# A change to a kernel

A Trainium2 kernel in raw Bass. Each change is traced through the code before it is run; then its result is given, and at the end why.

## The inputs

From the reference program:

~~~python
D_MODEL = 1024
BATCH = 1
SEQ = 512
DEPTH = 2
GRID_W = 64
CTX_LEN = 256
ROPE_BASE = 10000.0
Q_BLOCK = 128
EPS = 1e-6
MLA_HEADS = D_MODEL // 128
MLA_NOPE = 64
MLA_ROPE = 32
MLA_QK = MLA_NOPE + MLA_ROPE
MLA_V = 64
Q_LORA = 3 * D_MODEL // 8
KV_LORA = D_MODEL // 4
MLA_IN = Q_LORA + KV_LORA + MLA_ROPE
CONV_CH = D_MODEL // 2
CONV_K = 31
EVEN_IN = MLA_IN + 2 * CONV_CH
EVEN_OUT = MLA_HEADS * MLA_V + CONV_CH
RW_N = 64
RW_HEADS = D_MODEL // 128
RW_DIM = RW_HEADS * RW_N
DECAY_LORA = 64
ICLR_LORA = 64
GATE_LORA = 128
SHIFT_K = 3
RW_IN = 3 * RW_DIM + 2 * DECAY_LORA + 2 * ICLR_LORA + GATE_LORA
GN_EPS = 64e-5
NA_HEADS = D_MODEL // 128
NA_DIM = 64
WIN_H = 8
WIN_W = 16
NA_IN = 3 * NA_HEADS * NA_DIM
ODD_IN = RW_IN + NA_IN
ODD_OUT = RW_DIM + NA_HEADS * NA_DIM
N_EXPERTS = 16
D_EXPERT = D_MODEL
EC_FACTOR = 2
N_HEADS = 16
HEAD_DIM = D_MODEL // N_HEADS
HD = N_HEADS * HEAD_DIM
ROT_DIM = HEAD_DIM // 4
ROPE_THETA = 500000.0
N_KV_GROUPS = 2
CMP_LEN = 32
def setup_inputs(seed=0):
    out = dict(first_inputs(seed))
    for name, value in second_inputs(seed + 1).items():
        if name != "x":
            out[name + "_2"] = value
    return out
def setup_inputs(seed=0):
    import zlib
    import numpy as np
    out = dict(_drawn_inputs(seed))
    spreads = {}
    factors = {'norm1_g': 3.21,
     'mla_q_norm': 8.0,
     'mla_kv_norm': 7.194,
     'mla_q_g': 8.0,
     'mla_k_g': 8.0,
     'cv_dw_b': 5.405,
     'cv_ln_g': 4.174,
     'cv_ln_b': 8.0,
     'rw_w2': 4.635,
     'rw_k_k': 4.117,
     'rw_k_a': 3.308,
     'rw_r_k': 2.944,
     'rw_gn_g': 5.622,
     'rw_gn_b': 8.0,
     'na_q_g': 8.0,
     'na_k_g': 8.0,
     'na_rpb': 6.93,
     'a_norm_2': 4.938,
     'a_b_f_2': 2.942,
     'a_q_gain_2': 8.0,
     'a_k_gain_2': 7.623,
     'kv_norm_2': 8.0,
     'kc_pe_2': 8.0,
     'vc_pe_2': 63.198,
     'kc_gain_2': 8.0,
     'ks_gain_2': 8.0,
     'kw_gain_2': 8.0,
     'b_norm_2': 8.0,
     'b_b_gate_2': 49.39,
     'b_q_gain_2': 8.0,
     'f_norm_2': 2.744,
     'f_conv_b_2': 5.716}
    for name, (base, spread) in spreads.items():
        noise = np.random.default_rng([zlib.crc32(name.encode()), seed]).standard_normal(out[name].shape)
        drawn = base * np.exp(spread * noise) if base else spread * noise
        out[name] = __import__('jax').numpy.asarray(drawn.astype(out[name].dtype))
    for name, factor in factors.items():
        out[name] = (out[name] * factor).astype(out[name].dtype)
    return out
~~~

## The kernel

This version passes the check below. Parts that the changes do not touch are left out, as marked.

~~~python
from collections import namedtuple
from contextlib import ExitStack
import concourse.bass as bass
import numpy as np
from concourse import mybir
F32 = mybir.dt.float32
F32R = mybir.dt.float32r
I32 = mybir.dt.int32
ALU = mybir.AluOpType
ACT = mybir.ActivationFunctionType
AX_X = mybir.AxisListType.X
P = 128
D = 1024
KD = D // P
SEQ = 512
# ... lines 16 to 18 left out
NT = LT + CT
TOK = SEQ + CTX
# ... lines 21 to 41 left out
    def sem(self, name):
        s = self.nc.alloc_semaphore(f"{name}_{Stage.turn}", num=self.next)
        self.next += 1
        self.sems.append(s)
        return s
# ... lines 47 to 55 left out
        self.eng, self.sem, self.n = eng, sem, 0
# ... lines 57 to 63 left out
        block = st.block()
        @block.sync
        def _(sp):
            for dst, src in pairs:
                sp.dma_start(dst, src).then_inc(landed, 16)
            if mod is not None:
                mod.load_first(sp)
            sp.wait_ge(landed, 16 * len(pairs))
        @block.scalar
        def _(act):
            for dst, src in ahead:
                act.dma_start(dst, src).then_inc(ahead_landed, 16)
def modulation(nc, cT, padded, select4, ada_w, ada_b, modT, ident, first=(), rest=()):
    W, HK, NL, G = 512, 2, 8, 32
# ... lines 78 to 85 left out
        mod = st.sb("mod", [2, NCH * D])
# ... lines 87 to 102 left out
        block = st.block()
# ... lines 104 to 118 left out
        def _(act):
            act.wait_ge(zeroed, 1)
            act.wait_ge(first_landed, 16 * len(first))
            nc.scalar.activation(padded[:, :, 0:2], cT, ACT.Silu).then_inc(silu_ready, 1)
            for n in range(NCH):
                act.wait_ge(used, STEPS * (n + 1))
                if n >= 2:
                    act.wait_ge(summed, PER * (n - 1))
                nc.scalar.activation(sums[:, n % 2, :], ps[n % 2][:, :], ACT.Copy).then_inc(sums_kept, 1)
# ... lines 128 to 191 left out
    def __init__(self, nc, ctx, mods, groups, before, sums=None, per=4):
        self.nc, self.before, self.mods, self.per = nc, before, mods, per
# ... lines 194 to 307 left out
        block = st.block()
        @block.sync
        def _(sp):
            if first:
                mod.load_first(sp)
            if early is not None:
                early.load_first(sp)
            if mod is not None:
                mod.sync(sp, chunks)
                mod.store(sp, chunks)
# ... lines 318 to 386 left out
        def _(pool):
            for u, (first, count, gain, shift, k) in enumerate(units if shifted else ()):
                pool.wait_ge(kept, u + 1)
                nc.gpsimd.tensor_scalar(lowT[:, k, first * P:(first + count) * P], part[:, u % 4, 0:count * P],
                                        shift[:, k:k + 1], None, ALU.add).then_inc(low_ready, 1)
# ... lines 392 to 422 left out
    before = [sum(len(units(p)) for p in pieces[:c]) for c in range(len(pieces) + 1)]
# ... lines 424 to 437 left out
        block = st.block()
        @block.sync
        def _(sp):
            for c, (job, a, b) in enumerate(pieces):
                if early is not None and c < RING:
                    continue
                if c >= RING:
                    sp.wait_ge(split, c - RING + 1)
                sp.dma_start(land[:, c % RING, :, 0:b - a], wv[:, :, job[1] + a:job[1] + b]).then_inc(landed[c % RING], 16)
            if mod is not None:
                mod.load_first(sp)
        @block.gpsimd
        def _(pool):
            for k in range(len(low_landed)):
                pool.dma_start(hl[:, k, :], low_from[:, k, :]).then_inc(low_landed[k], 16)
            for dst, src in beside:
                pool.dma_start(dst, src).then_inc(beside_done, 16)
            if beside:
                pool.wait_ge(beside_done, 16 * len(beside))
# ... lines 457 to 539 left out
def normed_linear(nc, x, segments, h, w, jobs, ident, heads=(), RING=3, beside=(), early=None, arrived=None, guest=None,
                  conv=None):
    hh, hl = h
    PW, NB, HK, HD = 256, 4, KD // 2, 64
# ... lines 544 to 557 left out
    before = [sum(len(units(p)) for p in pieces[:c]) for c in range(len(pieces) + 1)]
    with Stage(nc) as st:
# ... lines 560 to 587 left out
        block = st.block()
        @block.sync
        def _(sp):
            for c, (job, a, b) in enumerate(pieces):
                if early is not None and c < RING:
                    continue
                if c >= RING:
                    sp.wait_ge(split, c - RING + 1)
                sp.dma_start(land[:, c % RING, :, 0:b - a], wv[:, :, job[1] + a:job[1] + b]).then_inc(landed[c % RING], 16)
                if guest is not None and c == RING - 1:
                    guest.load(sp)
        @block.gpsimd
        def _(pool):
            if conv is not None:
                conv.clear(pool)
# ... lines 603 to 620 left out
        def _(pe):
            def turn_tile(i):
                pe.wait_ge(normed, i + 1)
                for half in range(2):
                    if i >= 2:
                        pe.wait_ge(rows_split if not shifted else moved, 2 * (i - 2) + half + 1)
                    for k in range(HK):
                        kk = half * HK + k
                        mm = nc.tensor.transpose(tp[i % 2 * 2 + half][:, k, :], xn[:, i % 2, kk * P:(kk + 1) * P],
# ... lines 630 to 666 left out
        def _(act):
# ... lines 668 to 685 left out
            def rows_hi_part(i):
# ... lines 687 to 689 left out
                for half in range(2):
# ... lines 691 to 696 left out
                    for k in range(HK):
                        kk = half * HK + k
                        ins = nc.scalar.activation(hh[:, kk, cols], tp[i % 2 * 2 + half][:, k, :], ACT.Copy,
                                                   scale=gain[:, kk:kk + 1])
# ... lines 701 to 737 left out
        def _(dve):
# ... lines 739 to 757 left out
            def rows_lo_part(i):
# ... lines 759 to 761 left out
                for half in range(2):
                    ks = slice(half * HK, (half + 1) * HK)
                    src = tp[i % 2 * 2 + half]
                    if shift is not None:
# ... lines 766 to 768 left out
                        for k in range(HK):
                            kk = half * HK + k
                            ins = nc.vector.tensor_scalar(part[:, half, k, :], src[:, k, :], gain[:, kk:kk + 1],
                                                          shift[:, kk:kk + 1], ALU.mult, ALU.add)
# ... lines 773 to 777 left out
                    for k in range(HK):
                        kk = half * HK + k
                        ins = nc.vector.scalar_tensor_tensor(out=hl[:, kk, cols], in0=src[:, k, :],
                                                             scalar=gain[:, kk:kk + 1], in1=hh[:, kk, cols].bitcast(F32),
# ... lines 782 to 824 left out
            if guest is not None:
                guest.clear(chain)
# ... lines 827 to 872 left out
def product_norm(nc, parts, w, x, early, bufs, gain, nT, ffn, side):
    (oh, ol), (hh, hl) = parts, nT
    wh, wl, xn, row = bufs
    HK, NL, NC = KD // 2, 2, 4
# ... lines 877 to 891 left out
        block = st.block()
        @block.sync
        def _(sp):
            for c in range(NL, NC):
                c0, g = chunks[c]
                sp.wait_ge(split, HK + c - NL)
                sp.dma_start(land[:, c % NL, :, :], wv[g][:, :, c0:c0 + 512]).then_inc(landed[c % NL], 16)
            sp.dma_start(row, gain.partition_broadcast(P)).then_inc(row_landed, 16)
            ffn.early.load_first(sp)
            if side is not None:
                side.load_first(sp)
# ... lines 903 to 1055 left out
        block = st.block()
        @block.sync
        def _(sp):
            if mod is not None:
                mod.sync(sp, pieces)
                mod.store(sp, pieces)
        @block.tensor
        def _(pe):
            if mod is not None:
                mod.tensor(pe, pieces, mod_ps)
        @block.gpsimd
        def _(pool):
            for i, t in enumerate(tiles):
                pool.wait_ge(normed, i + 1)
                nc.gpsimd.tensor_tensor(z[:, t], z[:, t], gain.unsqueeze(1).broadcast_to([P, heads, dim]), ALU.mult) \
                    .then_inc(gained, 1)
            pool.wait_ge(gained, n)
        @block.scalar
        def _(act):
            if pre:
                act.wait_ge(assembled, 1)
            for i, t in enumerate(tiles):
                nc.scalar.activation(sq[:, i], z[:, t], ACT.Square).then_inc(squared, 1)
            act.wait_ge(mean_ready, 1)
            nc.scalar.activation(rt[:, :, :], ss[:, :, :], ACT.Sqrt).then_inc(root_ready, 1)
            if mod is not None:
                mod.scalar(act, pieces, mod_ps)
# ... lines 1083 to 1131 left out
        block = st.block()
        @block.sync
        def _(sp):
            if early is not None and rows is not None:
                early.load_first(sp)
            if rows is not None:
                sp.wait_ge(*rows)
            with nc.allow_non_contiguous_dma("rows to columns"):
                for dst, src in beside:
                    sp.dma_start(dst, src).then_inc(beside_landed, 16)
            if early is not None and rows is None:
                early.load_first(sp)
            if beside:
                sp.wait_ge(beside_landed, 16 * len(beside))
        @block.tensor
        def _(pe):
            for u, (srcs, dst, eng) in enumerate(jobs):
                if u >= 4:
                    pe.wait_ge(kept, u - 3)
                c = 0
                for s in srcs:
                    r, m = s.shape[0], s.shape[1]
                    mm = nc.tensor.transpose(ps[u % 4][0:m, c:c + r], s, ident[0:r, 0:r])
                    c += r
                mm.then_inc(turned, 1)
        @block.scalar
        def _(act):
            for u, (srcs, dst, _) in enumerate(jobs if split else ()):
                act.wait_ge(turned, u + 1)
                m, c = srcs[0].shape[1], sum(s.shape[0] for s in srcs)
                nc.scalar.activation(dst[0], ps[u % 4][0:m, 0:c], ACT.Copy).then_inc(hi_ready, 1)
        @block.vector
        def _(dve):
            for u, (srcs, dst, eng) in enumerate(jobs):
                dve.wait_ge(turned, u + 1)
                m, c = srcs[0].shape[1], sum(s.shape[0] for s in srcs)
                src = ps[u % 4][0:m, 0:c]
                if split:
                    dve.wait_ge(hi_ready, u + 1)
                    nc.vector.tensor_tensor(dst[1], src, dst[0].bitcast(F32), ALU.subtract).then_inc(kept, 1)
                elif eng is None:
                    nc.vector.tensor_copy(dst, src).then_inc(kept, 1)
                else:
                    eng(dst, src).then_inc(kept, 1)
# ... lines 1176 to 1183 left out
        block = st.block()
        @block.sync
        def _(sp):
            for dst, src in ahead:
                sp.dma_start(dst, src).then_inc(ahead_landed, 16)
        @block.gpsimd
        def _(pool):
            for u, (src, _, _) in enumerate(jobs):
                n = src.shape[1]
                if u >= 4:
                    pool.wait_ge(turned, u - 3)
                nc.gpsimd.tensor_copy(dup[u % 4][:, 0:n], src.unsqueeze(2).broadcast_to([P, n, 2, 64])) \
                    .then_inc(doubled, 1)
        @block.tensor
        def _(pe):
            for u, (src, _, _) in enumerate(jobs):
                pe.wait_ge(doubled, u + 1)
                if u >= 4:
                    pe.wait_ge(kept, u - 3)
                for i in range(src.shape[1]):
                    mm = nc.tensor.transpose(ps[u % 4][:, i * P:(i + 1) * P],
                                             dup[u % 4][:, i].rearrange("p y d -> p (y d)"), ident)
                mm.then_inc(turned, 1)
        @block.scalar
        def _(act):
            for u, (src, hi, _) in enumerate(jobs):
                act.wait_ge(turned, u + 1)
                nc.scalar.activation(hi, ps[u % 4][:, 0:src.shape[1] * P], ACT.Copy).then_inc(hi_ready, 1)
        @block.vector
        def _(dve):
            for u, (src, hi, lo) in enumerate(jobs):
                c = src.shape[1] * P
                dve.wait_ge(hi_ready, u + 1)
                if lo is None:
                    nc.vector.tensor_tensor(hi[64:P], ps[u % 4][64:P, 0:c], hi[64:P].bitcast(F32), ALU.subtract) \
                        .then_inc(kept, 1)
                else:
                    nc.vector.tensor_tensor(lo, ps[u % 4][:, 0:c], hi.bitcast(F32), ALU.subtract).then_inc(kept, 1)
# ... lines 1222 to 1266 left out
        block = st.block()
        @block.sync
        def _(sp):
            if early is not None:
                early.load_first(sp)
# ... lines 1272 to 1347 left out
        def _(pool):
            nc.gpsimd.memset(one[:, :], 1.0).then_inc(one_set, 1)
            pool.wait_ge(one_set, 1)
            for i, u in enumerate(units):
                p = pr[:, i % SB, 0:u[1]]
                pool.wait_ge(inv, i + 1)
                gate = one[:, :] if u[4] is None else u[4]
                nc.gpsimd.tensor_scalar(p, p, ri[:, i % SM:i % SM + 1], gate, ALU.mult, ALU.mult).then_inc(normed, 1)
# ... lines 1356 to 1402 left out
def vector_steps(nc, steps):
    with Stage(nc) as st:
        chained = st.sem("chained")
        block = st.block()
        @block.vector
        def _(dve):
            steps(Chain(dve, chained))
# ... lines 1410 to 1420 left out
        for _ in range(min(n, self.left())):
# ... lines 1422 to 1435 left out
class ConvBeside:
# ... lines 1437 to 1440 left out
    def enter(self, st):
        self.cleared, self.gated = st.sem("padding_cleared"), st.sem("gates_ready")
    def clear(self, pool):
        self.nc.gpsimd.memset(self.hp, 0.0).then_inc(self.cleared, 1)
# ... lines 1445 to 1450 left out
    def keep_gate(self, f0):
        def keep(ps, chain, f, r):
            if f0 + f == 0 and r[0] == 0:
                chain.eng.wait_ge(self.cleared, 1)
# ... lines 1455 to 1472 left out
def conv_norm(nc, acc, outT, gain, bias, ident, copy, early, loads):
    W = 4 * P
    with Stage(nc) as st:
# ... lines 1476 to 1490 left out
        block = st.block()
        @block.sync
        def _(sp):
            early.load_first(sp)
            sp.wait_ge(turned, NT)
            for dst, src in loads:
                sp.dma_start(dst, src).then_inc(gates_landed, 16)
            sp.wait_ge(gates_landed, 16 * len(loads))
        @block.gpsimd
        def _(pool):
            nc.gpsimd.tensor_copy(*copy).then_inc(moved, 1)
            pool.wait_ge(moved, 1)
        @block.tensor
        def _(pe):
            for t in range(NT):
                for c in range(4):
                    mm = nc.tensor.transpose(rows[t][:, c * P:(c + 1) * P], acc(c, t * P, (t + 1) * P), ident)
                mm.then_inc(turned, 1)
            for t in range(NT):
                pe.wait_ge(normed, t + 1)
                if t >= 2:
                    pe.wait_ge(kept, t - 1)
                for k in range(4):
                    mm = nc.tensor.transpose(cols[t % 2][:, k, :], xn[:, t % 3, k * P:(k + 1) * P], ident)
                mm.then_inc(back, 1)
        @block.scalar
        def _(act):
            act.wait_ge(var_ready, 1)
            nc.scalar.activation(rt[:, :], rt[:, :], ACT.Sqrt).then_inc(root_ready, 1)
            for t in range(NT):
                act.wait_ge(back, t + 1)
                for k in range(4):
                    ins = nc.scalar.activation(outT[:, k, t * P:(t + 1) * P], cols[t % 2][:, k, :], ACT.Silu,
                                               bias=bias[:, k:k + 1], scale=gain[:, k:k + 1])
                ins.then_inc(kept, 1)
# ... lines 1526 to 1550 left out
        block = st.block()
        @block.vector
        def _(dve):
            for row in range(2):
                nc.vector.scalar_tensor_tensor(out=gm[:, row, :], in0=modT[:, part, :, row], scalar=plus, in1=g,
                                               op0=ALU.add, op1=ALU.mult)
class RowGains:
    def __init__(self, nc, ctx, d, i, rows, mod_dram):
# ... lines 1559 to 1562 left out
        self.loads = [(self.hid[:, :], d["norm2_g"][i].partition_broadcast(P))]
        for r in range(rows):
            self.loads.append((self.gain[:, r, :], mod_dram[r, 4 * D:5 * D].partition_broadcast(P)))
            self.loads.append((self.shift[:, r, :], mod_dram[r, 3 * D:4 * D].partition_broadcast(P)))
# ... lines 1567 to 1570 left out
def mixture(nc, d, i, x, nt, mod_dram, cst, gains, arrived, landed, loaded):
    ident = cst["ident"]
    w1, w3, w2 = d["moe_w1"][i], d["moe_w3"][i], d["moe_w2"][i]
# ... lines 1574 to 1578 left out
    HK, QK = KD // 2, KD // 4
    LW, CW = D // 2, D // 4
    W = LW + (CW if CR else 0)
    order = [(w, 0, q) for w in (w1, w3) for q in range(4)]
    for e in range(1, E):
        order += [(w1, e, q) for q in range(4)] + [(w3, e, q) for q in range(4)] + [(w2, e - 1, q) for q in range(4)]
    order += [(w2, E - 1, q) for q in range(4)]
# ... lines 1586 to 1591 left out
    lat_rows = sum_dram.rearrange("t (n d) -> (t n) d", d=LW)
    ctx_rows = sum_dram.rearrange("t (n d) -> (t n) d", d=CW)
    with Stage(nc) as st:
# ... lines 1595 to 1624 left out
        py = st.ps("down_ps", [P, D])
# ... lines 1626 to 1650 left out
        block = st.block()
        before = list(loaded)
# ... lines 1653 to 1657 left out
        def _(sp):
# ... lines 1659 to 1671 left out
            for n in range(2):
                sp.dma_start(g2r[n * 64:(n + 1) * 64, 0:LW],
                             mod_dram[0, 5 * D + n * LW:5 * D + (n + 1) * LW].partition_broadcast(64)).then_inc(g2_landed, 16)
            for n in range(4 if CR else 0):
                sp.dma_start(g2r[n * 32:(n + 1) * 32, LW:W],
# ... lines 1677 to 1689 left out
        def _(pool):
# ... lines 1691 to 1704 left out
            for e in range(E):
# ... lines 1706 to 1711 left out
                scatter(e, 0, lat_rows, slice(0, LW))
                if CR:
                    scatter(e, 1, ctx_rows, slice(LW, W))
        @block.tensor
        def _(pe):
# ... lines 1717 to 1756 left out
            def turn_rows(e):
                pe.wait_ge(gathered[e % 2], 16 * (e // 2 + 1))
                for half in range(2):
                    for kk in range(HK):
                        k = half * HK + kk
                        c = k // QK * QK * P + k % QK
                        mm = nc.tensor.transpose(misc[half][:, kk * R:(kk + 1) * R], rows[e % 2][:, c:c + QK * P - 1:QK],
                                                 ident[0:R, 0:R])
                    mm.then_inc(rows_turned, 1)
            def latent_part(out, v, g):
# ... lines 1767 to 1769 left out
                for kk in range(QK):
                    k = q * QK + kk
                    for n in range(2):
                        mm = nc.tensor.matmul(out[n * 64:(n + 1) * 64, 0:LW], v[:, k, 0:LR],
                                              land[c][:, kk, n * LW:(n + 1) * LW], start=(k == 0), stop=(k == KD - 1),
# ... lines 1775 to 1777 left out
            def context_part(out, v, g):
                c = g % NL
                q = order[g][2]
                for kk in range(QK):
                    k = q * QK + kk
                    for n in range(4):
                        mm = nc.tensor.matmul(out[n * 32:(n + 1) * 32, LW:W], v[:, k, LR:R],
                                              land[c][:, kk, n * CW:(n + 1) * CW], start=(k == 0), stop=(k == KD - 1),
# ... lines 1786 to 1794 left out
            def turn_hidden(e):
                pe.wait_ge(hid_ready, e + 1)
                for part in range(NS):
                    for j in range(LW // P if part == 0 else CW // P):
                        c = part * LW + j // QK * QK * P + j % QK
# ... lines 1800 to 1870 left out
        def _(dve):
# ... lines 1872 to 1884 left out
            def rows_out(e, used_up):
# ... lines 1886 to 1888 left out
                for part, cols in ((0, slice(0, LW)), (1, slice(LW, W)))[0:NS]:
# ... lines 1890 to 1941 left out
QL, KVL, RD, DQ = 384, 256, 32, 96
CONV = 512
def even_layer(nc, d, x, modT, gates, cst, mod_dram, ahead, next_loads):
    ident = cst["ident"]
    seg = lambda g: [(0, LT, g, None), (LT, CT, g, None)]
    with ExitStack() as ctx:
# ... lines 1948 to 1951 left out
        with ExitStack() as c1:
            conv_rest = sb("conv_rest", [P, CTX + TOK], c1)
            gm = sb("gm1_0", [P, 2, KD], c1)
            U = sb("mla_in", [P, NT, QL + KVL + RD], c1)
# ... lines 1956 to 1969 left out
            with nc.sbuf_tensor("h1T_0", [P, KD, TOK], F32R) as hT, nc.sbuf_tensor("h1T_low_0", [P, KD, TOK], F32R) as hl:
                def keepU(c0):
                    return lambda ps, chain, t, a, b: nc.vector.tensor_copy(U[:, t, c0 + a:c0 + b], ps)
# ... lines 1973 to 1989 left out
            with ExitStack() as c2:
# ... lines 1991 to 1995 left out
                norm_turn(nc, U, QL, cq[0], seg(cst["q_norm"]), ident, lowT=cq[1], early=uq,
                          mod=mod, chunks=range(2), first=True, taps=taps)
                norm_turn(nc, U[:, :, QL:QL + KVL], KVL, ckv[0], seg(cst["kv_norm"]), ident, lowT=ckv[1], early=ukv,
# ... lines 1999 to 2011 left out
            def assemble(chain):
                last = nc.vector.tensor_copy(Z[:, :, :, 0:64].rearrange("p t h d -> p (t h) d"),
                                             V[:, :, :, 0:64].rearrange("p t h d -> p (t h) d"))
                for t in tiles:
                    last = nc.vector.tensor_copy(Z[:, t, :, 64:DQ], U[:, t, QL + KVL:].unsqueeze(1)
# ... lines 2017 to 2034 left out
        add_gated(nc, catT, KD, d["ev_w_out"], x, list(range(NT)), lambda t: gates[:, 0 if t < LT else 1, :], gains.loads,
# ... lines 2036 to 2067 left out
def wkv_direction(nc, back, LW, CC, AD, U, kk, V, YT, BS, S, em, etm, mid, spare, spare2, cst):
# ... lines 2069 to 2084 left out
    with Stage(nc) as st:
# ... lines 2086 to 2110 left out
        block = st.block()
# ... lines 2112 to 2122 left out
        def _(pool):
# ... lines 2124 to 2133 left out
            def key_rates(s):
# ... lines 2135 to 2139 left out
                chain(tt(Bt[:, :, :], sl(kk, order[s]), sl(AD, order[s]), ALU.mult))
            def scaled(s):
                r = U[:, 0:4, order[s]:order[s] + RC]
# ... lines 2143 to 2209 left out
        def _(dve):
# ... lines 2211 to 2213 left out
            def decay_sums(s):
# ... lines 2215 to 2217 left out
                tt(e1[:, :, :], sl(CC, c0), perk(mid[:, :, c0 // RC]), ALU.subtract).then_inc(sm["e1_ready"], 1)
                dve.wait_ge(sm["e1_ready"], s + 1)
                tt(At[s % 2][:, :, :], e1[:, :, :], sl(LW, c0), ALU.subtract).then_inc(sm["e2_ready"], 1)
            def effective_keys(s):
# ... lines 2222 to 2224 left out
                chain(stt(out=ke[:, :, :], in0=sl(AD, c0), scalar=1.0, in1=perk(cst["k_a"]), op0=ALU.subtract,
                          op1=ALU.mult))
                stt(out=ke[:, :, :], in0=ke[:, :, :], scalar=1.0, in1=U[:, 4:8, c0:c0 + RC], op0=ALU.add, op1=ALU.mult) \
                    .then_inc(sm["k_eff_ready"], 1)
            def scaled_queries(s):
                A = At[s % 2]
                dve.wait_ge(sm["exp2"], s + 1)
                stt(out=A[:, :, :], in0=sl(kk, order[s]), scalar=-1.0, in1=A[:, :, :], op0=ALU.mult, op1=ALU.mult) \
# ... lines 2233 to 2244 left out
            def scaled_state(s):
                c = order[s] // RC
                for p0 in (0, 64):
                    ins = tt(S0[s % 2][p0:p0 + 64, :, p0:p0 + 64], S[p0:p0 + 64, :, :],
                             em[p0:p0 + 64, :, c].unsqueeze(2).broadcast_to([64, 4, 64]), ALU.mult)
                ins.then_inc(sm["s0_ready"], 1)
            def new_state(s):
                c = order[s] // RC
                dve.wait_ge(sm["state_done"], s + 1)
                for p0 in (0, 64):
                    ins = tt(S[p0:p0 + 64, :, :], S0[s % 2][p0:p0 + 64, :, p0:p0 + 64],
# ... lines 2256 to 2258 left out
                chain(tt(S, S, etm[:, :, c].unsqueeze(2).broadcast_to([P, 4, 64]), ALU.mult))
            def output_rows(s):
                c0 = order[s]
                dve.wait_ge(sm["y_done"], lats[s] + 1)
                tt(sl(YT, c0), sl(YT, c0), yp, ALU.add).then_inc(sm["y_read"], 1)
# ... lines 2264 to 2320 left out
        def _(pe):
# ... lines 2322 to 2461 left out
                                if n < LC - 1 or hb == co:
                                    mm(bx[g][hb, cols], Pm[g][hb, q, :], X[g][hb, q, :], start=True, stop=True,
                                       skip_group_check=True)
                                ins = mm(bz[g][o, cols], X[g][hb, q, :], Pm[g][hb, q, :], start=True, stop=True,
                                         skip_group_check=True)
                        ins.then_inc(sm["xz_done"], 1)
                    side(s, n)
                side(s, LV - 1)
                for g in range(2):
                    pe.wait_ge(sm["z_kept"], 2 * LC * s + 2 * LC - 2 + g + 1)
                    for q in range(4):
                        ins = mm(bp[g][co, q * B:(q + 1) * B], Lb[g][ro, q, :], Z[s % 2][g][ro, q, ro], start=True,
                                 stop=True, skip_group_check=True)
                    ins.then_inc(sm["prod_done"], 1)
# ... lines 2476 to 2482 stand in the diff
        keepm = st.sb("keep", [P, TOK])
        LW2 = st.sb("difference", [P, TOK])
        tot = st.sb("total", [P, 4, NCHUNK])
        ps = [st.ps(f"lora_ps{i}", [P, 512]) for i in range(4)]
        summed = st.sem("summed")
# ... lines 2488 to 2493 stand in the diff
        mod_ps = [st.ps(f"ada_ps{i}", [P, 512]) for i in range(4)]
        @block.sync
        def _(sp):
            mod.load_first(sp)
# ... lines 2498 to 2503 stand in the diff
                if u >= 4:
                    pe.wait_ge(kept, u - 3)
                nc.tensor.matmul(ps[u % 4][:, 0:b - a], (w2, a2)[q][p0:p0 + 64, j * P:(j + 1) * P],
                                 T[p0:p0 + 64, q, a:b], start=True, stop=True).then_inc(summed, 1)
                if u == 7:
                    mod.partial(pe, 0, mod_ps)
            mod.total(pe, 0, mod_ps)
            mod.partial(pe, 1, mod_ps)
            mod.total(pe, 1, mod_ps)
        @block.scalar
        def _(act):
            for u, (q, j, (a, b)) in enumerate(units):
                act.wait_ge(summed, u + 1)
                nc.scalar.activation((LW, AD)[q][:, j, a:b], ps[u % 4][:, 0:b - a], ACT.Sigmoid,
                                     bias=cst[("w0", "a0")[q]][:, dr, j:j + 1]).then_inc(kept, 1)
# ... lines 2519 to 2521 left out
            nc.scalar.activation(em[:, :, :], mid[:, :, :], ACT.Exp)
            nc.scalar.activation(etm[:, :, :], tot[:, :, :], ACT.Exp)
# ... lines 2524 to 2527 left out
        def _(dve):
# ... lines 2529 to 2531 left out
            chain(nc.vector.memset(keepm[:, :], 1.0))
            chain(nc.vector.memset(km[:, :, 0:1], 0.0))
            for j in range(4):
                dve.wait_ge(kept, 2 * j + 2)
                chain(nc.vector.tensor_scalar(LW[:, j, :], LW[:, j, :], -DECAY, None, ALU.mult))
                chain(nc.vector.tensor_tensor_scan(CC[:, j, :], keepm[:, :], LW[:, j, :], 0.0, ALU.mult, ALU.add))
                if back:
                    nc.vector.tensor_copy(tot[:, j, :], by(CC)[:, j, :, RC - 1])
                    chain(nc.vector.tensor_tensor(LW2[:, :], LW[:, j, :], CC[:, j, :], ALU.subtract))
                    last = nc.vector.tensor_tensor(by(CC)[:, j], LW2[:, :].rearrange("p (c t) -> p c t", t=RC),
                                                   tot[:, j, :].unsqueeze(2).broadcast_to([P, NCHUNK, RC]), ALU.add)
                    chain(last)
            m, e = (RC // 2, 0) if back else (RC // 2 - 1, RC - 1)
# ... lines 2545 to 2551 stand in the diff
        eps = st.sb("eps", [P, 1])
        ps = [st.ps(f"norm_ps{i}", [P, 512]) for i in range(4)]
        eps_ready = st.sem("eps_ready")
        squared = st.sem("squared")
        summed = st.sem("summed")
        root = st.sem("root_ready")
# ... lines 2558 to 2563 stand in the diff
        units = [(j, r) for j in range(4) for r in ((0, SEQ), (SEQ, TOK))]
        @block.sync
        def _(sp):
            for dst, src in loads:
                sp.dma_start(dst, src).then_inc(landed, 16)
            mod.sync(sp, chunks)
# ... lines 2570 to 2575 stand in the diff
                nc.scalar.activation(kk[:, j, :], U[:, 4 + j, :], ACT.Copy, scale=cst["k_k"][:, j:j + 1]).then_inc(keyed, 1)
                act.wait_ge(keyed, j + 1)
                nc.scalar.activation(sq[:, j, :], kk[:, j, :], ACT.Square).then_inc(squared, 1)
                if j == 1:
                    mod.keep_partial(act, 0, mod_ps)
            act.wait_ge(eps_ready, 1)
            for u, (j, (a, b)) in enumerate(units):
                act.wait_ge(summed, u + 1)
                nc.scalar.activation(inv[:, j, a:b], ps[u % 4][:, 0:b - a], ACT.Sqrt, bias=eps[:, :]).then_inc(root, 1)
            mod.keep_total(act, 0, mod_ps)
            mod.keep_partial(act, 1, mod_ps)
            nc.scalar.activation(T[:, 0, :], T[:, 0, :], ACT.Tanh)
            nc.scalar.activation(T[:, 2, :], T[:, 2, :], ACT.Sigmoid)
            for c in chunks[2:]:
# ... lines 2590 to 2606 left out
        def _(dve):
            chain = Chain(dve, chained)
            nc.vector.memset(eps[:, :], 1e-12).then_inc(eps_ready, 1)
            for j in range(4):
                dve.wait_ge(root, 2 * j + 2)
                chain(nc.vector.reciprocal(inv[:, j, :], inv[:, j, :]))
                chain(nc.vector.tensor_tensor(kk[:, j, :], kk[:, j, :], inv[:, j, :], ALU.mult))
GN_EPS = 64e-5
def group_norm_gate(nc, YT, BS, VT, v_kept, T, g2, cst, catT, g2_dram, loads, landed, early):
    with Stage(nc) as st:
# ... lines 2617 to 2627 left out
        block = st.block()
        @block.sync
        def _(sp):
            sp.dma_start(VT, v_kept).then_inc(v_landed, 16)
            sp.dma_start(g2, g2_dram).then_inc(g2_landed, 16)
            for dst, src in loads:
                sp.dma_start(dst, src).then_inc(landed, 16)
            early.load_first(sp)
        @block.tensor
        def _(pe):
# ... lines 2638 to 2643 left out
            for j in range(4):
                pe.wait_ge(added, j + 1)
                spread(pm[j][:, :], YT[:, j, :], mean_summed)
# ... lines 2647 to 2650 left out
            for j in range(4):
                pe.wait_ge(centred, j + 1)
                nc.tensor.matmul(pm[j][:, :], g2[:, j * P:(j + 1) * P], T[:, 2, 0:SEQ], start=True, stop=True) \
                    .then_inc(gate_summed, 1)
        @block.gpsimd
        def _(pool):
            for j in range(4):
                pool.wait_ge(bonus_ready, j + 1)
                nc.gpsimd.tensor_tensor(YT[:, j, :], YT[:, j, :], sq[:, j, :], ALU.add).then_inc(added, 1)
            pool.wait_ge(added, 4)
        @block.scalar
        def _(act):
            for j in range(4):
                nc.scalar.activation(inv[:, j, :], BS[:, j, :], ACT.Copy, scale=cst["r_k"][:, j:j + 1]).then_inc(rated, 1)
            for j in range(4):
                act.wait_ge(centred, j + 1)
                nc.scalar.activation(sq[:, j, :], YT[:, j, :], ACT.Square).then_inc(squared, 1)
# ... lines 2668 to 2671 left out
            for j in range(4):
                act.wait_ge(scaled, j + 1)
                nc.scalar.activation(YT[:, j, :], YT[:, j, :], ACT.Identity, scale=cst["gn_g"][:, j:j + 1],
                                     bias=cst["gn_b"][:, j:j + 1]).then_inc(gained, 1)
        @block.vector
        def _(dve):
# ... lines 2678 to 2683 left out
            for j in range(4):
                dve.wait_ge(mean_summed, j + 1)
                nc.vector.scalar_tensor_tensor(out=YT[:, j, :], in0=pm[j][:, :], scalar=-1.0 / 64, in1=YT[:, j, :],
                                               op0=ALU.mult, op1=ALU.add).then_inc(centred, 1)
            for j in range(4):
# ... lines 2689 to 2691 left out
                tt(YT[:, j, :], YT[:, j, :], inv[:, j, :], ALU.mult).then_inc(scaled, 1)
            for j in range(4):
                dve.wait_ge(gained, j + 1)
                dve.wait_ge(gate_summed, j + 1)
                tt(catT[:, j, :], YT[:, j, :], pm[j][:, :], ALU.mult)
NDR = 14
def odd_layer(nc, d, x, modT, gates, cst, mod_dram, ahead, arrived):
# ... lines 2699 to 2701 left out
    with ExitStack() as outer, ExitStack() as ctx:
# ... lines 2703 to 2708 left out
        with nc.sbuf_tensor("h1T_1", [P, KD, TOK], F32) as hT:
# ... lines 2710 to 2749 left out
        U = sb("rk", [P, 8, TOK])
        T = sb("lora_in", [P, 3, TOK])
        V = sb("v_rows", [P, NT, RW])
        masks = {n: sb(n, list(d[n].shape)) for n in ("levels", "incl", "strict", "pair_ones")}
        S = sb("state", [P, 4, 64])
# ... lines 2755 to 2757 left out
        with nc.sbuf_tensor("h1T_low_1b", [P, KD, TOK], F32R) as hl:
# ... lines 2759 to 2770 left out
                return steps
            rg = [(0, SEQ), (SEQ, TOK)]
            linear(nc, (hh, hl), KD, d["od_w_in"],
                   [("feat", 0, 512, rg, shifted(U, 0, 0)), ("feat", 512, 512, rg, shifted(U, 4, 4)),
                    ("feat", 1024, 512, rg, shifted(VF, 0, 8)), ("feat", 1536, 384, rg, shifted(T, 0, 12))], RING=2,
                   low_from=low_dram, beside=odd_loads)
        kk, LW = hT[:, 0:4, :], hT[:, 4:8, :]
        BS = sb("bonus_rates", [P, 4, SEQ])
        with ExitStack() as c1:
            cst = cst | {n: b[...] for n, b in masks.items()}
            YT = x[:, LT:NT, :].rearrange("p t (u v) -> p (t u) v", v=SEQ)
            w2, a2 = (x[:, i // 2, i % 2 * 512:(i % 2 + 1) * 512] for i in (3, 4))
            with ExitStack() as c2:
# ... lines 2784 to 2801 stand in the diff
            group_norm_gate(nc, YT, BS, VT[:, :, :], v_kept, T, g2[:, :], cst, catT, d["rw_g2"],
                            [(x[:, 0:LT, :], x_kept), (gates[:, 0, :], mod_dram[0, 2 * D:3 * D].partition_broadcast(P))], x_landed, out_early)
        ctx.close()
        gains = RowGains(nc, outer, d, 1, 1, mod_dram)
        add_gated(nc, catT, KD, d["od_w_out"], x, tiles[:LT], lambda t: gates[:, 0, :], gains.loads, gains.combine, out_early,
                  (x_landed, 32))
        return gains
F_TILES = 2816 // P
NCMP = (SEQ - 32) // 16 + 1
def forget_sums(nc, F, b_f, negs):
    with Stage(nc) as st:
        fT = st.sb("fT", [H16, SEQ])
        ab = st.sb("abs", [H16, SEQ])
# ... lines 2815 to 2820 left out
        block = st.block()
        @block.scalar
        def _(act):
            act.wait_ge(absed, 1)
            nc.scalar.activation(ex[:, :], ab[:, :], ACT.Exp, scale=-1.0).then_inc(exped, 1)
            act.wait_ge(exped, 1)
            nc.scalar.activation(ex[:, :], ex[:, :], ACT.Ln, bias=1.0).then_inc(logged, 1)
# ... lines 2828 to 2848 left out
def forgetting(nc, d, x, cst, arrived):
    ident = cst["ident"]
    tiles = list(range(LT))
    with ExitStack() as ctx:
# ... lines 2853 to 2881 left out
        vector_steps(nc, constants)
# ... lines 2883 to 2902 left out
def conv_ffn(nc, d, layer, x, cst, product, side=None, out=None):
# ... lines 2904 to 2928 left out
        st = ctx.enter_context(Stage(nc))
# ... lines 2930 to 2943 left out
        block = st.block()
        rows = (2, 3, 0, 1)
        @block.sync
        def _(sp):
            for c in range(NL, CHUNKS):
                if c >= NL + AHEAD:
                    sp.wait_ge(split, c - NL + 1 - AHEAD)
                sp.dma_start(land[:, c % NL, :], source(c)).then_inc(landed[c % NL], 16)
            if out is not None:
                for i, t in enumerate(rows):
                    sp.wait_ge(row_added, i + 1)
                    sp.dma_start(out[0, t * P:(t + 1) * P, :], x[:, t, :]).then_inc(row_stored, 16)
                sp.wait_ge(row_stored, 16 * len(rows))
# ... lines 2957 to 3051 left out
class Positions:
    def __init__(self, nc, ctx, d):
# ... lines 3054 to 3071 left out
        vector_steps(nc, lambda chain: nc.vector.memset(pos[:, :], 0))
# ... lines 3073 to 3107 left out
class Compress:
    after = 1
    def __init__(self, nc, ident, w1, w2, loads, raw, pe_c, zc, vb, gain, cos, sin, stacks, compressed):
        self.nc, self.ident, self.w1, self.w2, self.loads = nc, ident, w1, w2, loads
# ... lines 3112 to 3130 left out
    def load(self, sp):
        for dst, src in self.loads:
            sp.dma_start(dst, src).then_inc(self.landed, 16)
    def clear(self, chain):
        chain(self.nc.vector.memset(self.blk[:, :, :, :, :], 0.0))
        self.nc.vector.memset(self.zc, 0.0)
        chain(self.nc.vector.memset(self.vb, 0.0))
# ... lines 3138 to 3164 left out
    def tensor(self, pe):
# ... lines 3166 to 3175 left out
        pe.wait_ge(self.landed, 16 * len(self.loads))
# ... lines 3177 to 3189 left out
        for g in range(2):
            for k in range(2):
                mm(self.out[0:32, g * 64:(g + 1) * 64], self.hid[:, k, 32 * g:32 * g + 32], self.w2[:, 0, k, :], start=(k == 0),
                   stop=(k == 1), skip_group_check=True)
        for g in range(2):
            for k in range(2):
                ins = mm(self.out[:, 128 + g * 64:192 + g * 64], self.rep[:, k, g].rearrange("p a b -> p (a b)"),
                         self.w2[:, 1, k, :], start=(k == 0), stop=(k == 1), skip_group_check=True)
# ... lines 3198 to 3250 left out
def compressed_attention(nc, qs, kch, kcl, ET, mask, gate, cst):
# ... lines 3252 to 3254 left out
    with Stage(nc) as st:
# ... lines 3256 to 3268 left out
        cleared = st.sem("cleared")
# ... lines 3270 to 3275 left out
        block = st.block()
# ... lines 3277 to 3316 left out
        def _(pool):
            for t in range(LT - 1):
                nc.gpsimd.memset(E[:, t, :, blocks[t]:], 0.0).then_inc(cleared, 1)
        @block.vector
        def _(dve):
# ... lines 3322 to 3331 left out
            def normalised(i):
# ... lines 3333 to 3342 left out
                if t < LT - 1:
                    dve.wait_ge(cleared, t + 1)
# ... lines 3345 to 3362 left out
        block = st.block()
        @block.tensor
        def _(pe):
            for t in range(LT):
                mm = nc.tensor.transpose(ps[:, t, :], gT[:, t * P:(t + 1) * P], ident[0:n, 0:n])
            mm.then_inc(turned, 1)
        @block.scalar
        def _(act):
            act.wait_ge(biased, 1)
            nc.scalar.activation(gt, gt, ACT.Sigmoid).then_inc(gated, 1)
            act.wait_ge(gated, 1)
        @block.vector
        def _(dve):
            for dst, src in copies:
                nc.vector.tensor_copy(dst, src)
            dve.wait_ge(turned, 1)
            nc.vector.tensor_tensor(gt, ps[:, :, :], bias.unsqueeze(1).broadcast_to(list(gt.shape)), ALU.add).then_inc(biased, 1)
def sparse_attention(nc, d, x, cst, side):
    ident = cst["ident"]
    tiles = list(range(LT))
    with ExitStack() as ctx:
# ... lines 3384 to 3396 left out
        with ExitStack() as c1:
# ... lines 3398 to 3401 left out
            w1, w2 = sb("cmp_w1", [P, 2, 16, 256], c1), sb("cmp_w2", [P, 2, 2, 64], c1)
            loads = [(w1[:, s], d[n + "_w1"].rearrange("(m p) h -> p m h", p=P)) for s, n in enumerate(("kc", "vc"))]
            loads += [(w2[:, s], d[n + "_w2"].rearrange("(k p) n -> p k n", p=P)) for s, n in enumerate(("kc", "vc"))]
# ... lines 3405 to 3421 left out
            guest = Compress(nc, ident, w1, w2, loads, raw, side.pe_c, zc[:, :, :, :], vb[:, :, :], cst["kc_gain"], C[:, LT], Sn[:, LT],
# ... lines 3423 to 3458 left out
def build(nc, d, out):
    with ExitStack() as ctx:
# ... lines 3461 to 3465 left out
        cst = {n: sb(n, list(d[n].shape)) for n in names}
# ... lines 3467 to 3469 left out
        loads = [(x[:, 0:LT, :], d["x"].rearrange("(t p) d -> p t d", p=P)),
                 (x[:, LT:NT, :], d["ctx"].rearrange("(t p) d -> p t d", p=P))]
        loads += [(cst[n][...], d[n]) for n in names if n not in ("conds", "ident")]
        loads += [(cst[n][...], d[n].partition_broadcast(P)) for n in wide]
        needed = [(cst[n][...], d[n]) for n in ("conds", "ident")]
        cst = {n: a[...] for n, a in cst.items()}
# ... lines 3476 to 3488 left out
        def ahead(c, groups, before, sums=None, per=4):
# ... lines 3490 to 3492 left out
        with nc.sbuf_tensor("gates0", [P, 2, D], F32) as gates:
            modulation(nc, cst["conds"], padded, select4[:, :], d["ada_w"][0], d["ada_b"][0], modT[0], cst["ident"],
                       needed, loads)
# ... lines 3496 to 3505 left out
        conv_ffn(nc, d, 1, x, cst, product, out=out)
def host_inputs(a):
    f = lambda v: np.ascontiguousarray(v)
    col = lambda v: f(np.asarray(v).reshape(-1, P).T)
# ... lines 3510 to 3518 left out
    o["cv_w"] = f(a["cv_dw_w"][0].T.reshape(4, P, -1).transpose(1, 0, 2))
# ... lines 3520 to 3532 left out
    o["shift_w"] = f(a["rw_shift_w"][0].T.reshape(15, P, 3).transpose(1, 0, 2))
# ... lines 3534 to 3537 left out
    for n in ("rw_w2", "rw_a2"):
# ... lines 3539 to 3541 left out
    before = (i[:, None] < i[None, :]).astype(np.float32)
    o["strict"] = np.stack([before, before.T], 1)
    o["incl"] = np.stack([before + o["ident"], before.T + o["ident"]], 1)
# ... lines 3545 to 3549 left out
    qc, kc, dr = i % 64, np.arange(64), np.arange(1, NDR + 1)
# ... lines 3551 to 3553 left out
    drow = dr[None, :] - (i // 64)[:, None]
# ... lines 3555 to 3573 left out
    n, q = np.arange(32), np.arange(SEQ).reshape(LT, P).T
# ... lines 3575 to 3588 left out
~~~

## The check

Each version is built for the chip and then run in the instruction-level simulator with its race detector on. The run must end, and the outputs must be finite and agree with the reference within bounds. A version can fail by a data race, a semaphore race, a deadlock, NaN or inf, wrong values, a read of memory that it has not written, or a refusal by the build. The simulator fills memory that was never written with NaN and refuses most reads of bytes that still belong to an earlier tile.

## Change 1, to the kernel above

~~~diff
--- before.py
+++ after.py
@@ -2476,7 +2476,7 @@
             between(NCHUNK - 1)
             solve(NCHUNK - 1)
             state(NCHUNK - 1)
-def decay_and_rate(nc, dr, T, LW, CC, AD, em, etm, mid, w2, a2, cst, mod):
+def decay_and_rate(nc, dr, T, LW, CC, AD, em, etm, mid, S, w2, a2, cst, mod):
     back = dr == 1
     p0 = 64 * dr
     with Stage(nc) as st:
@@ -2488,6 +2488,7 @@
         kept = st.sem("kept")
         sums = st.sem("sums_ready")
         chained = st.sem("chained")
+        cleared = st.sem("cleared")
         block = st.block()
         units = [(q, j, r) for q in range(2) for j in range(4) for r in ((0, SEQ), (SEQ, TOK))]
         chunks = range(2)
@@ -2498,6 +2499,10 @@
             mod.sync(sp, chunks)
             mod.store(sp, chunks)
             sp.wait_ge(mod.stored, 16 * mod.mods["stores"])
+        @block.gpsimd
+        def _(pool):
+            nc.gpsimd.memset(S[:, :, :], 0.0).then_inc(cleared, 1)
+            pool.wait_ge(cleared, 1)
         @block.tensor
         def _(pe):
             for u, (q, j, (a, b)) in enumerate(units):
@@ -2545,7 +2550,7 @@
             nc.vector.tensor_copy(mid[:, :, :], by(CC)[:, :, :, m])
             chain(nc.vector.tensor_tensor(tot[:, :, :], by(CC)[:, :, :, e], by(CC)[:, :, :, m], ALU.subtract))
             dve.sem_inc(sums, 1)
-def head_unit_keys(nc, U, kk, T, cst, mod, loads):
+def head_unit_keys(nc, U, kk, T, YT, cst, mod, loads):
     with Stage(nc) as st:
         sq = st.sb("squares", [P, 4, TOK])
         inv = st.sb("inverse_norm", [P, 4, TOK])
@@ -2558,6 +2563,7 @@
         keyed = st.sem("keys_ready")
         chained = st.sem("chained")
         landed = st.sem("landed")
+        cleared = st.sem("cleared")
         chunks = range(4)
         mod_ps = [st.ps(f"ada_ps{i}", [P, 512]) for i in range(4)]
         block = st.block()
@@ -2570,6 +2576,10 @@
             mod.store(sp, chunks)
             sp.wait_ge(mod.stored, 80)
             sp.wait_ge(landed, 16 * len(loads))
+        @block.gpsimd
+        def _(pool):
+            nc.gpsimd.memset(YT[:, :, :], 0.0).then_inc(cleared, 1)
+            pool.wait_ge(cleared, 1)
         @block.scalar
         def _(act):
             for j in range(4):
@@ -2784,18 +2794,14 @@
                 mod = ahead(c2, [(1, 2 * D)], 12)
                 turn(nc, [([VF[:, j, t * P:(t + 1) * P] for j in range(4)], V[:, t, :], None) for t in tiles], ident,
                      beside=[(v_kept, VF[:, :, 0:SEQ])], early=mod)
-                head_unit_keys(nc, U, kk, T, cst, mod, [(w2, d["rw_w2"]), (a2, d["rw_a2"])])
+                head_unit_keys(nc, U, kk, T, YT, cst, mod, [(w2, d["rw_w2"]), (a2, d["rw_a2"])])
             with ExitStack() as c2:
                 CC, AD = (sb(n, [P, 4, TOK], c2) for n in ("log_w_sum", "rate"))
                 em, etm, mid = (sb(n, [P, 4, NCHUNK], c2) for n in ("exp_mid", "exp_rest", "mid_sum"))
-                def clear(chain):
-                    nc.vector.memset(YT[:, :, :], 0.0)
-                vector_steps(nc, clear)
                 for dr in range(2):
-                    vector_steps(nc, lambda chain: nc.vector.memset(S[:, :, :], 0.0))
                     with ExitStack() as c3:
                         mod = ahead(c3, [(1, 4 * D + D * dr)], 16 + 2 * dr, per=2)
-                        decay_and_rate(nc, dr, T, LW, CC, AD, em, etm, mid, w2, a2, cst, mod)
+                        decay_and_rate(nc, dr, T, LW, CC, AD, em, etm, mid, S, w2, a2, cst, mod)
                     wkv_direction(nc, dr == 1, LW, CC, AD, U, kk, V, YT, BS, S[:, :, :], em, etm, mid,
                                   catT[:, 0:4, :], x[:, 0:LT, :], cst)
             VT, g2 = sb("v_turned", [P, 4, SEQ], c1), sb("g2", [P, RW], c1)
~~~

### Trace

1. The diff, hunk by hunk.
- Hunk 1: `decay_and_rate` gains the parameter `S` (SBUF `state`, [128, 4, 64]).
- Hunk 2: a new semaphore `cleared` in that stage.
- Hunk 3: a new GpSimd stream there: `memset(S[:, :, :], 0.0)`, increment `cleared`, wait for 1.
- Hunk 4: `head_unit_keys` gains the parameter `YT`.
- Hunk 5: a new semaphore `cleared` in that stage.
- Hunk 6: a new GpSimd stream there: `memset(YT[:, :, :], 0.0)`, increment, wait.
- Hunk 7: the call sites pass `YT` and `S`; one `vector_steps` stage for `YT` and one for `S` per `dr` are removed.

2. Argument positions. The signature `..., em, etm, mid, S, w2, a2, cst, mod` meets the call `..., em, etm, mid, S, w2, a2, cst, mod`. The signature `nc, U, kk, T, YT, cst, mod, loads` meets `nc, U, kk, T, YT, cst, mod, [...]`. Both line up. `YT` is bound in `c1` before `with ExitStack() as c2`, and `S = sb("state", ...)` is bound earlier in `odd_layer`, so both names exist at the calls.

3. Operand legality. The Trainium skill, "PSUM — Partial Sum Buffer", states that GpSimd cannot touch PSUM. `S` comes from `sb`, and `YT` is a view of `x`, which a DMA loads (`x[:, 0:LT, :]` in `loads`), so both are SBUF. Shape of `YT`: SEQ = 512 gives LT = 4, CTX = 256 gives CT = 2, NT = 6. `x[:, 4:6, :]` is [128, 2, 1024], rearranged with v = 512 to [128, 4, 512]: one contiguous run of 2048 elements per partition, partitions from dim 0 alone. GpSimd memsets of SBUF views are an ordinary operation of that engine.

4. Semaphores. Each `cleared` receives one increment of 1 and one wait for 1 on the same queue. `decay_and_rate` runs for dr = 0 and dr = 1, each under its own `with Stage(nc) as st`, and `sem` allocates `f"{name}_{Stage.turn}"` with `num=self.next`. Could the dr = 1 wait be met by a stale value from dr = 0? The reset lies in lines 47 to 55, which are left out; `summed`, `kept` and `sums` count from zero on each call (`act.wait_ge(summed, u + 1)` from u = 0), so `cleared`, made by the same `st.sem`, starts as they do. One more semaphore per stage is small growth. A second `@block.gpsimd` in the same block would be a concern; none is printed in either function, and the unchanged context around each hunk shows `sync` followed by `tensor` or `scalar`. Lines 2590 to 2606 and 2524 to 2527 are left out.

5. Does the `YT` memset overlap the weight loads of `head_unit_keys`? `w2, a2 = (x[:, i // 2, i % 2 * 512:(i % 2 + 1) * 512] for i in (3, 4))`. For i = 3: `x[:, 1, 512:1024]`. For i = 4: `x[:, 2, 0:512]`. These lie in tiles 1 and 2 of `x`; `YT` covers tiles 4 and 5. In fp32 bytes per partition, the loads write 6144 to 10239 and the memset writes 16384 to 24575. The DMAs `sp.dma_start(dst, src).then_inc(landed, 16)` and the memset are disjoint.

6. Does anything else in `head_unit_keys` touch `x[:, 4:6, :]`? The printed accesses are `kk` (`hT[:, 0:4, :]`), `U`, `T`, `cst["k_k"]`, and the stage's own `sq`, `inv`, `eps`, `ps`, `mod_ps`. The `mod` buffers are allocated by `ahead(c2, ...)` through `ctx`; their definitions are left out. One name needs more care: `VF`, defined in lines 2755 to 2757, left out. `VF[:, j, ...]` for j in 0..3 over TOK = 768 columns is 3072 elements, and since `x` serves as scratch here, `VF` may be a view of `x`. Its last readers are in `turn`: the transposes, and the DMA `beside=[(v_kept, VF[:, :, 0:SEQ])]`. That stage ends its sync stream with `sp.wait_ge(beside_landed, 16 * len(beside))`, so the DMA has landed within it, and the transposes are waited on through `dve.wait_ge(turned, u + 1)`. `head_unit_keys` receives no `VF`. Whatever `VF` aliases, its last read precedes the block in which the memset now sits.

7. Is `YT` still zero at its first read? The reader is `tt(sl(YT, c0), sl(YT, c0), yp, ALU.add)` in `wkv_direction` for dr = 0. Between the new memset's stage and that read stand `decay_and_rate` for dr = 0, the allocation of `CC`, `AD`, `em`, `etm`, `mid`, the `ahead(c3, ...)` call and the earlier part of `wkv_direction` itself, which also takes `x[:, 0:LT, :]`. Of `x`, `decay_and_rate` takes only `w2` and `a2`, which it reads. `pool.wait_ge(cleared, 1)` holds the GpSimd queue until the memset completes, before the block ends. The memset runs once, outside `for dr in range(2)`, so dr = 1 adds onto the dr = 0 result as before.

8. The `S` memset, trip by trip. For dr = 0: `decay_and_rate` touches `T`, `LW`, `CC`, `AD`, `em`, `etm`, `mid`, `keepm`, `LW2`, `tot`, `w2`, `a2`, the `cst` biases, the `mod` buffers and PSUM; none is `state`, its own allocation in `ctx`. The first read is `scaled_state`: `tt(S0[...], S[p0:p0 + 64, :, :], em...)` in the next stage, after the wait on `cleared`. For dr = 1: the last writer before the memset is `chain(tt(S, S, etm[...]...))` in `new_state` of the dr = 0 `wkv_direction`. `chain` attaches a semaphore to that instruction, and a block boundary separates it from the memset. Earlier the memset followed on the same engine; now it is cross-engine, so the order rests on that boundary. The boundary code is left out. The printed code already hands uncounted writes across engines through it: `nc.scalar.activation(em[:, :, :], mid[:, :, :], ACT.Exp)` carries no increment and is read by the vector engine in the following stage. The boundary therefore completes engine work.

9. Neighbours on GpSimd. Each new stream holds the memset and its wait only. The Trainium skill, "GPSIMD Engine Reference", warns that consecutive Pool instructions are no barrier between cores; the Pool instructions of `wkv_direction` come after `pool.wait_ge(cleared, 1)`, which is the completion wait that page asks for. Sharing the port pair with the vector engine blocks one instruction briefly and changes no value.

10. What left with the removed blocks: each `vector_steps` held a `chained` semaphore with no increment or wait (the memsets were not chained) and one block boundary. With them gone, `head_unit_keys` is followed directly by `decay_and_rate` (dr = 0), and `wkv_direction` (dr = 0) by `decay_and_rate` (dr = 1), each with a boundary still between. DMAs at those ends: `head_unit_keys` waits `mod.stored` 80 and `landed` 32; `decay_and_rate` waits `mod.stored`. The removed blocks held no DMA wait, so no in-flight transfer loses its cover.

11. Weighing. No fault follows from the printed lines. The riskiest new access is the `YT` memset moved one stage earlier into scratch `x`: it is disjoint from `x[:, 1, 512:1024]` and `x[:, 2, 0:512]`, the earlier DMA read of `VF` is closed by `sp.wait_ge(beside_landed, 16 * len(beside))` and the transposes through `dve.wait_ge(turned, u + 1)`, and its completion by `pool.wait_ge(cleared, 1)`. The remaining doubt lies in the omitted lines of the two stages. The version is expected to pass.

Verdict before the run: it passes the check (chance of passing: 88 in 100).

### Result

The version passed the check. It also gave the right result on a Trainium2 chip.

## Why change 1 passed

A near version failed with a data race:

~~~text
RaceCondition: Single-core race (core 0)
READ(state) without proper synchronization with prior op WRITE(state) which is Pool instruction #199, but this READ is only synchronized with Pool instructions through #198.
Prior Instruction I-14432 :  PL Memset out=[dt.float32@state_set:[[256, 128], [1, 256]]] mode=Const constant=0 
Current Instruction I-15040 : DVE TensorTensor out=[dt.float32@S_scaled0_24_set:[[512, 64], [128, 4], [1, 64]]] in=[dt.float32@state_set:[[256, 64], [1, 256]], dt.float32@exp_mid_set+4:[[24, 64], [6, 4], [0, 64]]] op=AluOpType.mult 
~~~

From that version to this one:

~~~diff
--- before.py
+++ after.py
@@ -2489,4 +2489,5 @@
         sums = st.sem("sums_ready")
         chained = st.sem("chained")
+        cleared = st.sem("cleared")
         block = st.block()
         units = [(q, j, r) for q in range(2) for j in range(4) for r in ((0, SEQ), (SEQ, TOK))]
@@ -2501,5 +2502,6 @@
         @block.gpsimd
         def _(pool):
-            nc.gpsimd.memset(S[:, :, :], 0.0)
+            nc.gpsimd.memset(S[:, :, :], 0.0).then_inc(cleared, 1)
+            pool.wait_ge(cleared, 1)
         @block.tensor
         def _(pe):
@@ -2562,4 +2564,5 @@
         chained = st.sem("chained")
         landed = st.sem("landed")
+        cleared = st.sem("cleared")
         chunks = range(4)
         mod_ps = [st.ps(f"ada_ps{i}", [P, 512]) for i in range(4)]
@@ -2576,5 +2579,6 @@
         @block.gpsimd
         def _(pool):
-            nc.gpsimd.memset(YT[:, :, :], 0.0)
+            nc.gpsimd.memset(YT[:, :, :], 0.0).then_inc(cleared, 1)
+            pool.wait_ge(cleared, 1)
         @block.scalar
         def _(act):
~~~

The change moves two zeroing memsets onto GpSimd. The exposed place is the hand-over of `state` from that memset to the vector engine's `scaled_state` in the next stage, `tt(S0[s % 2][...], S[p0:p0 + 64, :, :], em[...])`. The pair that keeps it right is `.then_inc(cleared, 1)` followed by `pool.wait_ge(cleared, 1)`: the GpSimd queue cannot reach the end of its block before the memset has completed.

The near version had a bare `nc.gpsimd.memset(S[:, :, :], 0.0)`. Its message names I-14432, the Pool memset of `state_set` (128 × 256 elements, that is [128, 4, 64]), against I-15040, the TensorTensor writing `S_scaled0_24_set`. The read was synchronized with Pool instructions only through #198, and the memset is #199.

The rule comes from the message: the block boundary did not order that trailing, uncounted GpSimd write before the next stage's read. The Trainium skill, "GPSIMD Engine Reference", agrees that a Pool instruction's completion gates what waits on its semaphore. The removed vector memset ran on the reading engine, in its own stage before `decay_and_rate`, two stages before the read, and passed uncounted.

The `YT` memset carries the same pair; the message does not show that it needs the pair. The bare `YT` memset stands before the `state` memset in the GpSimd queue, so it lies within the Pool instructions through #198 with which the vector engine was already synchronized. It covers tiles 4 and 5 of `x`, apart from `w2` and `a2` in tiles 1 and 2.

The trace in hindsight. Step 8 decided it by citing the wait on `cleared` before the first read of `S`; step 7 cited the same wait for `YT`. Step 11 named the `YT` memset the riskiest access, but the near version's race was on `state`. Step 8 is false in "The boundary therefore completes engine work": the near version's boundary covered Pool only through #198, not memset #199; the uncounted `em` example concerns ScalarE alone. The pass shows that step 8's dr = 1 order holds, likely through a wait in `chain(tt(S, S, ...))` followed by the boundary; the code of both is left out. Steps 4, 6 and 8 rested on left-out lines: the semaphore reset, `VF`, the `mod` buffers, the boundary. The pass settles that `cleared` is safe on both calls and that no second GpSimd stream conflicts.

To carry over. When a memset moves to GpSimd as the last instruction of a block whose boundary is not known to cover GpSimd, and another engine reads the buffer in the next stage, check that a wait on its increment or an explicit drain completes it before the block ends. A boundary that covers uncounted work on one engine is no evidence that it covers GpSimd.
